# A change to a kernel

A Trainium2 kernel in raw Bass. Each change is traced through the code before it is run; then its result is given, and at the end why.

## The inputs

From the reference program:

~~~python
D_MODEL = 1024
BATCH = 1
SEQ = 256
DEPTH = 2
N_HEADS = 16
HEAD_DIM = D_MODEL // N_HEADS
MOBA_BLOCK = 256
MOBA_TOPK = 3
Q_CHUNK = 32
ROPE_THETA = 10000.0
RWKV_HEAD = 64
RWKV_HEADS = D_MODEL // RWKV_HEAD
DECAY_LORA = 64
AAA_LORA = 64
GATE_LORA = 128
LNX_EPS = 64e-5
D_FF = ((8 * D_MODEL // 3 + 127) // 128) * 128
CONV_WIDTH = 3
N_MIXERS = 2
N_ATTN_LAYERS = (DEPTH + N_MIXERS - 1) // N_MIXERS
N_RWKV_LAYERS = DEPTH // N_MIXERS
RMS_EPS = 1e-6
_first_inputs = first_inputs
_narrow_inputs = first_inputs
CHUNK = 64
Q_BLOCK = 128
MEM_LEN = 256
ROPE_THETA_2 = 500000.0
LN_EPS = 1e-5
DEEPNORM_ALPHA = (2.0 * DEPTH) ** 0.25
DEEPNORM_BETA = (8.0 * DEPTH) ** -0.25
DIFF_HEADS = 8
DIFF_HEAD_DIM = 64
DIFF_ROPE_DIM = DIFF_HEAD_DIM // 4
MLA_HEADS = 8
MLA_Q_RANK = 256
MLA_KV_RANK = 256
MLA_ROPE_DIM = 32
MLA_NOPE_DIM = 96
MLA_V_DIM = 128
IDX_HEADS = 16
IDX_DIM = 64
IDX_ROPE_DIM = IDX_DIM // 4
IDX_TOPK_MAX = 256
MEM_HEADS = 4
N_GROUPS = 4
EXPERTS_PER_GROUP = 4
def setup_inputs(seed=0):
    out = dict(first_inputs(seed))
    for name, value in second_inputs(seed + 1).items():
        if name != "x":
            out[name + "_2"] = value
    return out
def setup_inputs(seed=0):
    import zlib
    import numpy as np
    out = dict(_drawn_inputs(seed))
    spreads = {}
    factors = {'a_lambda_2': 8.0,
     'a_subln_g_2': 8.0,
     'b_q_norm_g_2': 8.0,
     'b_kv_norm_g_2': 8.0,
     'moe_b_group_2': 8.0,
     'moe_b_expert_2': 8.0}
    for name, (base, spread) in spreads.items():
        noise = np.random.default_rng([zlib.crc32(name.encode()), seed]).standard_normal(out[name].shape)
        drawn = base * np.exp(spread * noise) if base else spread * noise
        out[name] = jnp.asarray(drawn.astype(out[name].dtype))
    for name, factor in factors.items():
        out[name] = (out[name] * factor).astype(out[name].dtype)
    return out
~~~

## The kernel

This version passes the check below. Parts that the changes do not touch are left out, as marked.

~~~python
import math
from collections import namedtuple
from contextlib import ExitStack, contextmanager, nullcontext
import numpy as np
import concourse.bass as bass
from concourse import mybir
F32 = mybir.dt.float32
F32R = mybir.dt.float32r
I32 = mybir.dt.int32
ALU = mybir.AluOpType
ACT = mybir.ActivationFunctionType
AX = mybir.AxisListType.X
P = 128
# ... lines 14 to 19 left out
FT = F_FF // P
FU = FT // 2
N_EXPERTS, N_GROUPS, PER_GROUP, EXPERT_FF = 16, 4, 4, 512
EU = N_EXPERTS * EXPERT_FF // (2 * P)
# ... lines 24 to 32 left out
ALPHA = 4.0 ** 0.25
# ... lines 34 to 57 left out
        self.sem, self.base, self.count = sem, 0, 0
    def up(self, step=1, runs=1):
        self.count += step * runs
        return self.sem
    def at(self, n):
        return self.base + n
def build_program(nc, d, out):
    with ExitStack() as ctx:
# ... lines 66 to 71 left out
        ident = sb("ident", [P, P])
# ... lines 73 to 100 left out
        ps = ctx.enter_context(nc.psum_tensor("ps", [P, 8, 512], F32))
        def bank(b):
            return ps[:, b, :]
# ... lines 104 to 116 left out
        def sig(name):
            if name not in signals:
                signals[name] = Signal(ctx.enter_context(nc.semaphore(name)))
            return signals[name]
        end, running, open_block = {}, [], ExitStack()
# ... lines 122 to 132 left out
        def until(s, n=None):
            return s.sem, s.count if n is None else s.at(n)
# ... lines 135 to 185 left out
        def down_arrived(pe, j):
            a = max(a for a in moe_at if a <= j)
            pe.wait_ge(loaded_down[j % SLOTS].sem, 16 * ((moe_at.index(a) * EU + j - a) // SLOTS + 1))
# ... lines 189 to 193 left out
        bn, mv = stat[:, 8:32].rearrange("p (t c s) -> p t c s", t=T, c=2), stat[:, 32:36].rearrange("p (t s) -> p t s", t=T)
        unscaled = []
        def row_stats(dve, t, c):
            return dve.bn_stats(bn[:, t, c, :], h[:, t, c * 512:(c + 1) * 512])
        def add_residual(dve, t, c, scale, product):
            x = h[:, t, c * 512:(c + 1) * 512]
            link(dve, "dve_step", dve.scalar_tensor_tensor(x, x, scale, product, ALU.mult, ALU.add))
            row_stats(dve, t, c).then_inc(sig("dve_step").up(), 1)
# ... lines 202 to 206 left out
                    link(dve, "dve_step", dve.tensor_tensor(h[:, t, :], h[:, t, :], rows[:, 0, :], ALU.mult))
# ... lines 208 to 210 left out
                        link(dve, "dve_step", dve.tensor_tensor(h[:, t, :], h[:, t, :], rows[:, 1, :], ALU.add))
# ... lines 212 to 220 left out
        def mean_squares(dve, x, first):
# ... lines 222 to 227 left out
            else:
                dve.wait_ge(*until(sig("dve_step")))
# ... lines 230 to 236 left out
                link(dve, "dve_step", dve.tensor_tensor(ms, mean, mean, ALU.mult))
# ... lines 238 to 258 left out
        def norm_act(act, norm):
# ... lines 260 to 265 left out
            for c in row_halves():
                if norm.kind == "ln":
                    ins = act.activation(h[:, 1, c], h[:, 1, c], ACT.Identity, bias=shift[:, 1:2], scale=rstd[:, 1:2])
                else:
                    ins = act.activation(norm.src[:, 1, c], h[:, 1, c], ACT.Copy, scale=rstd[:, 1:2])
                ins.then_inc(ready.up(), 1)
        def norm_pe(pe, norm, place, after):
            ready, tp = [sig("normed_dve"), sig("normed_act")], sig("transposed")
            for k in range(KD):
                for t in range(T):
                    if norm.kind != "rows" and k % 4 == 0:
                        pe.wait_ge(ready[t].sem, ready[t].at(k // 4 + 1))
                    if norm.kind == "rows" and t == 0:
                        for x in {0: ("early_rows", "act"), 2: ("rows", "dve")}.get(k, ()):
                            pe.wait_ge(*end[x])
                    ins = pe.transpose(place(k)[:, t * P:(t + 1) * P], norm.src[:, t, k * P:(k + 1) * P], ident[:])
# ... lines 282 to 290 left out
        def from_rows(x, scale=None):
            return Norm("rows", scale, None, x, False)
        def norm_x_act(act, norm, xs, k):
            tp, made, high, split = sig("transposed"), sig("x_made"), sig("x_high"), sig("x_split")
            if norm.kind == "ln":
                for m in ((0, 1) if k == 0 else (k + 1,)):
                    if m < KD:
                        act.wait_ge(tp.sem, tp.at(split_turned(m)))
                        act.activation(xT[:, m, :], split_place(m), ACT.Identity, bias=norm.bias[:, m:m + 1], scale=norm.gain[:, m:m + 1]).then_inc(made.up(), 1)
                act.wait_ge(made.sem, made.at(k + 1))
                act.copy(xs[0][:, k, :], xT[:, k, :]).then_inc(high.up(), 1)
# ... lines 302 to 305 left out
            if norm.gain is None:
                act.copy(xs[0][:, k, :], split_place(k)).then_inc(high.up(), 1)
            else:
                act.activation(xs[0][:, k, :], split_place(k), ACT.Copy, scale=gain_of(norm, k)).then_inc(high.up(), 1)
# ... lines 310 to 323 left out
        def norm(kind, gain, bias=None, z=None):
# ... lines 325 to 327 left out
            with new_block() as block:
                tp, from_act, from_dve = sig("transposed"), sig("x_from_act"), sig("x_from_dve")
                @block.scalar
                def _(act):
                    norm_act(act, norm)
                    for k in (0, 1, 4, 5):
                        act.wait_ge(tp.sem, tp.at((k | 1) + 1))
                        if bias is None:
                            act.activation(xT[:, k, :], place(k), ACT.Copy, scale=gain[:, k:k + 1]).then_inc(from_act.up(), 1)
                        else:
                            act.activation(xT[:, k, :], place(k), ACT.Identity, bias=bias[:, k:k + 1], scale=gain[:, k:k + 1]).then_inc(from_act.up(), 1)
# ... lines 339 to 349 left out
                def _(pe):
                    fill(pe, 3, end["bank"])
                    norm_pe(pe, norm, place, {1: 2, 3: 2, 5: 2, 7: 2})
                    fill(pe, 4)
            end.update(act=until(from_act), dve=until(from_dve))
            if kind != "rms":
                unscaled.append(bias is not None)
        def norm_out(store):
            with new_block() as block:
# ... lines 359 to 362 left out
                    act.wait_ge(ms_ready.sem, ms_ready.at(1))
                    act.activation(std, ms, ACT.Sqrt).then_inc(root.up(), 1)
                @block.vector
# ... lines 366 to 371 stand in the diff
                    dve.wait_ge(centred.sem, centred.at(1))
                    dve.wait_ge(inv_ready.sem, inv_ready.at(1))
                    dve.scalar_tensor_tensor(h[:, 0, :], h[:, 0, :], rstd[:, 0:1], rows[:, 1, :], ALU.mult, ALU.add).then_inc(done.up(), 1)
                    for f, c in enumerate(row_halves()):
                        dve.scalar_tensor_tensor(h[:, 1, c], h[:, 1, c], mean[:, 1:2], rows[:, 0, c], ALU.subtract, ALU.mult).then_inc(centred.up(), 1)
                    for f, c in enumerate(row_halves()):
# ... lines 378 to 380 left out
                def _(sp):
                    stored = sig("stored")
                    for n, (t, c) in enumerate([(0, slice(0, D))] + [(1, c) for c in row_halves()]):
# ... lines 384 to 386 left out
        def transpose_all(pairs, scale=None, late=False):
            with new_block() as block:
                tp, free = sig("transposed"), [sig("act_evacuated"), sig("dve_evacuated")]
                jobs = [(s, o, t, f) for f in range(2) for s, o in pairs for t in range(T)]
                @block.tensor
                def _(pe):
                    pe.wait_ge(*end["turned"])
                    for n, (s, o, t, f) in enumerate(jobs):
                        if n == (0 if late else 4):
                            pe.wait_ge(*end["act"])
                        for k in range(4):
                            c = (4 * f + k) * P
                            last = pe.transpose(bank((n + 4) % 8)[:, k * P:(k + 1) * P], s[:, t, c:c + P], ident[:])
# ... lines 400 to 402 left out
                def evacuate(e):
                    def body(eng):
                        for n, (s, o, t, f) in enumerate(jobs):
# ... lines 406 to 410 left out
                            if e == 0:
                                ins = eng.copy(q, i) if scale is None else eng.activation(q, i, ACT.Copy, scale=scale)
                            else:
                                ins = eng.tensor_copy(q, i) if scale is None else eng.tensor_scalar(q, i, scale, None, ALU.mult)
# ... lines 415 to 418 left out
            end.update(pe=until(tp), act=until(free[0]), dve=until(free[1]))
            opened_by = [[until(free[e], n) for e in range(2)] for n in (2, 3, 4)]
            end.update(zip(("first_scores", "second_scores", "first_turns"), opened_by))
        def rope(dve, x, heads, dh, at, rot, cos, sin, tmp):
# ... lines 423 to 430 left out
            link(dve, "dve_step", dve.tensor_tensor(b[:, :, half:rot], v[:, :, 0:half], wide(sin[:, half:rot]), ALU.mult))
            return dve.tensor_tensor(v, a, b, ALU.add)
        PART = 1024
        def split_act(act, high, x, ready):
            act.copy(high, x).then_inc(ready.up(), 1)
        def split_dve(dve, low, x, high):
            return dve.tensor_tensor(low, x, high.bitcast(F32), ALU.subtract)
        def three(pe, out, a, b, start, stop):
            for n, (x, y) in enumerate(((0, 0), (0, 1), (1, 0))):
                last = pe.matmul(out, a[x], b[y], start=start and n == 0, stop=stop and n == 2, skip_group_check=True)
# ... lines 441 to 451 left out
        def split_projection(block, j0, units, src, xs, ws, act_evac, dve_evac, act_first=None, act_between=None, dve_between=None, norm=None, kept=False):
# ... lines 453 to 461 left out
            def _(act):
# ... lines 463 to 473 left out
                if "pe" in end and not kept:
                    act.wait_ge(*end["pe"])
# ... lines 476 to 536 left out
        def project(units, dest=None, src=None, rotary=None, residual=None, row_src=(), loads_due=None, norm=None, act_aside=None, dve_aside=None, kept=None):
            src = xT if src is None else src
            j0 = next_unit(units)
            with nullcontext(kept) if kept else split_operands(BUFS, COLS) as (xs, ws), new_block() as block:
# ... lines 541 to 571 left out
                def act_evac(act, u):
                    if residual is not None and u == units - 1:
                        load_root(act)
                    if residual is None:
                        act.wait_ge(used.sem, used.at(KD * (u + 1)))
                        for t in range(T):
                            act.copy(dest(u, t), bank(T * (u % 2) + t)).then_inc(evac.up(), 1)
# ... lines 579 to 608 left out
        def project_features(src, dst, units=2, act_aside=None, dve_aside=None, norm=None, operands=None):
            j0 = next_unit(units)
            with nullcontext(operands) if operands else split_operands(BUFS, COLS) as (xs, ws), new_block() as block:
# ... lines 612 to 624 left out
                def act_evac(act, u):
                    act.wait_ge(used.sem, used.at(KD * (u + 1)))
                    for n in range(2):
                        o = dst[:, 4 * u + 2 * n:4 * u + 2 * n + 2, :]
                        act.copy(o, bank(2 * (u % 2) + n).rearrange("p (m s) -> p m s", m=2)).then_inc(evac.up(), 1)
# ... lines 630 to 650 left out
        def attention(maps, q, k, v, dv, o, scale, masked, work, diff=False, halves=False):
# ... lines 652 to 661 left out
            with new_block() as block:
# ... lines 663 to 699 left out
                def _(dve):
                    if masked:
                        dve.wait_ge(mask_in.sem, mask_in.count)
                        dve.wait_ge(*until(sig("dve_step")))
                    for i in range(maps + MIX):
                        if i < maps:
# ... lines 706 to 709 left out
                            for t in range(T):
# ... lines 711 to 714 left out
                                else:
                                    dve.tensor_scalar(s_sb[:, b, c], bank(s_bank[i % ns])[:, c], scale, None, ALU.mult).then_inc(s_out.up(), 1)
# ... lines 717 to 726 left out
                                link(dve, "dve_step", dve.tensor_scalar(rs[:, b, :], rs[:, b, :], nlam[:], None, ALU.mult))
# ... lines 728 to 738 left out
                def _(act):
                    for i in range(maps + TURN):
                        if i >= TURN:
# ... lines 742 to 746 left out
                            act.copy(pT[:, m % 2, 0:n, :], bank(p_bank[m % 2])[:, 0:total].rearrange("p (c s) -> p c s", c=n)).then_inc(pT_ready.up(), 1)
                        if i < maps:
# ... lines 749 to 751 left out
                            for t in range(T):
# ... lines 753 to 755 left out
                                act.activation(x, x, ACT.Exp, bias=nmax[:, b, t:t + 1], scale=-1.0 if masked else 1.0, accum_out=sums[:, b, t:t + 1]).then_inc(p_ready.up(), 1)
# ... lines 757 to 761 left out
        with new_block() as block:
# ... lines 763 to 768 left out
            def _(act):
                act.dma_start(ident[:], d["ident"]).then_inc(ident_in.up(16), 16)
# ... lines 771 to 849 left out
        def ffn_stage(n_units, layer, norm, row_src=(), ahead=()):
# ... lines 851 to 854 left out
            with ExitStack() as space:
# ... lines 856 to 873 left out
                with new_block() as block:
                    x_ready, high, split, used = (sig(x) for x in ("x_split", "weights_high", "weights_split", "chunk_used"))
                    biased, conv_ready, act_ready, hid_made, hid_high, hid_ready = (sig(x) for x in ("gate_biased", "conv_ready", "gate_active", "hidden_made", "hidden_high", "hidden_ready"))
                    rows_in, ahead_in, summed = sig("rows_loaded"), sig("ahead_loaded"), sig("rows_finished")
# ... lines 878 to 880 left out
                    def _(pe):
# ... lines 882 to 907 left out
                        for t in range(T):
                            for n in range(2):
                                for c in (4, 5):
                                    mm = quarter(n_units - 1, c, t, n)
                                mm.then_inc(summed.up(), 1)
                        fill(pe, 4, 0)
                    @block.scalar
                    def _(act):
# ... lines 916 to 922 left out
                        act.wait_ge(*end["pe"])
# ... lines 924 to 929 left out
                        for u in range(n_units + 1):
                            b = u % 2
                            if u < n_units:
# ... lines 933 to 942 left out
                                for f in range(2):
                                    ft = 2 * u + f
                                    act.activation(conv[:, b, f, :], g[:, f, :], ACT.Identity, bias=col("conv_b", layer * FT + ft),
                                                   scale=col("conv_w", (layer * 3 + 2) * FT + ft)).then_inc(biased.up(), 1)
# ... lines 947 to 959 left out
                    def _(dve):
# ... lines 961 to 994 left out
                        for t in range(T):
                            for c in range(2):
                                dve.wait_ge(summed.sem, summed.at(2 * t + c + 1))
# ... lines 998 to 1014 left out
        def rwkv():
# ... lines 1016 to 1049 left out
            with new_block() as block:
# ... lines 1051 to 1057 left out
                def _(dve):
                    def step(ins):
                        link(dve, "dve_step", ins)
                    for x in ("act", "dve"):
                        dve.wait_ge(*end[x])
                    link(dve, "dve_step", dve.tensor_tensor(xx[:, :, 1:SEQ], xT[:, :, 0:SEQ - 1], xT[:, :, 1:SEQ], ALU.subtract))
                    link(dve, "dve_step", dve.tensor_scalar(xx[:, :, 0:1], xT[:, :, 0:1], -1.0, None, ALU.mult))
# ... lines 1065 to 1131 left out
                    def up(n, wo, hid):
                        for f in range(4):
                            pe.wait_ge(evac.sem, evac.at(n + f - 3))
                            for m in range(2):
                                c = (2 * f + m) * P
                                last = pe.matmul(bank((n + f) % 4)[:, m * SEQ:(m + 1) * SEQ], wo[:, c:c + P], hid, start=True, stop=True)
                            last.then_inc(mm.up(), 1)
# ... lines 1139 to 1189 left out
                def _(act):
# ... lines 1191 to 1207 left out
                    def copy_features(dst, n, f):
                        act.copy(dst[:, 2 * f:2 * f + 2, :], product(n + f).rearrange("p (m s) -> p m s", m=2)).then_inc(evac.up(), 1)
# ... lines 1210 to 1228 left out
                    act.activation(scratch, cum, ACT.Exp, scale=DECAY).then_inc(exp_ready.up(), 1)
                    act.wait_ge(diff_ready.sem, diff_ready.at(1))
                    act.wait_ge(exp_ready.sem, exp_ready.at(1))
                    act.activation(cum, cum, ACT.Exp, scale=-DECAY).then_inc(exp_ready.up(), 1)
                    act.activation(sgm, sgm, ACT.Exp, scale=DECAY).then_inc(exp_ready.up(), 1)
# ... lines 1234 to 1277 left out
            with new_block(apart=True) as block:
# ... lines 1279 to 1432 left out
                def _(act):
# ... lines 1434 to 1450 left out
                    for c in range(NCH):
                        for f in range(2 if c + 1 < NCH else 0):
                            wait(act, "bk_turned", 2 * c + f + 1)
                            act.copy(BKt[:, 4 * f:4 * f + 4, :], bank(NT_BANK + f).rearrange("p (m s) -> p m s", m=4)).then_inc(n["bk_copied"].up(), 1)
                        wait(act, "rhs_ready", c + 1)
                        act.copy(R[half(0)], by_pair(bank(VY)[0:64, :])).then_inc(n["rhs_copied0"].up(), 1)
                        wait(act, "u_ready", c + 1)
                        for g in range(2):
                            act.copy(UV[half(g), c, g, :, :], by_pair(bank(STEP_BANK)[half(g), :])).then_inc(n["u_copied"].up(), 1)
# ... lines 1460 to 1463 left out
                        for g in range(2):
                            act.copy(by_pair(Y)[half(1 - g)], by_pair(bank(VY + g)[half(1 - g), :])).then_inc(n["y_copied"].up(), 1)
# ... lines 1466 to 1584 left out
            end.update(pe=until(out_done), dve=until(sig("dve_step")), bank=6)
# ... lines 1586 to 1593 left out
        def final_norm_dve(dve, q):
            if q == 0:
                mean_squares(dve, "rms", False)
            if q == 2:
                root, rows_in = sig("row_root"), sig("rows_loaded")
                dve.wait_ge(root.sem, root.at(1))
                link(dve, "dve_step", dve.reciprocal(rstd, std))
# ... lines 1601 to 1608 left out
        def differential():
# ... lines 1610 to 1618 left out
            with new_block() as block:
# ... lines 1620 to 1624 left out
                def _(act):
                    act.wait_ge(*end["dve"])
# ... lines 1627 to 1631 left out
                def _(dve):
                    for t in range(T):
                        dve.wait_ge(sq.sem, sq.at(t + 1))
                        ins = dve.tensor_reduce(stat[:, 8 * t:8 * t + 8], tok(2)[:, t, :].rearrange("p (a f) -> p a f", f=P), AX, ALU.add)
                        ins.then_inc(sig("dve_step").up(), 1)
                    dve.wait_ge(*until(sig("dve_step")))
                    dve.tensor_scalar(stat[:, 0:16], stat[:, 0:16], 1.0 / P, LN_EPS, ALU.mult, ALU.add).then_inc(ms.up(), 1)
                    link(dve, "dve_step", dve.tensor_scalar(stat[:, 48:49], col("subln", 0), 1.0 - LAMBDA_INIT, None, ALU.mult))
                    dve.wait_ge(root.sem, root.at(1))
                    link(dve, "dve_step", dve.reciprocal(stat[:, 32:48], stat[:, 16:32]))
                    for f in range(2):
                        x = o.rearrange("p t (a f) -> p t a f", f=P)[:, :, 4 * f:4 * f + 4, :]
                        r = stat[:, 32:48].rearrange("p (t a o) -> p t a o", t=T, o=1)[:, :, 4 * f:4 * f + 4, :]
                        dve.tensor_tensor(x, x, r.broadcast_to([P, T, 4, P]), ALU.mult).then_inc(sig("dve_step").up(), 1)
                        end[("early_rows", "rows")[f]] = until(sig("dve_step"))
            end.update(dve=end["rows"], act=until(sig("row_root")))
            project(2, residual=ALPHA, row_src=(d["ln_g"][0], d["ln_b"][0]), norm=from_rows(o, stat[:, 48:49]))
        def cross_attention(layer):
# ... lines 1650 to 1654 left out
            project(2, residual=ALPHA, row_src=(d["ln_g"][3 * layer + 1], d["ln_b"][3 * layer + 1]), norm=from_rows(o))
        def mixture(layer, gain, shift, store=None):
# ... lines 1657 to 1674 left out
            gsum, dm, de, den = w[:, 136:138], w[:, 138:140], w[:, 140:142], w[:, 142:144]
            w1, w2, tmp = w[:, 144:146], w[:, 146:148], w[:, 148:156].rearrange("p (t n) -> p t n", t=T)
            comb = stat[:, 64:96].rearrange("p (t g e) -> p t g e", t=T, g=4)
# ... lines 1678 to 1683 stand in the diff
            xs = [wide[:, b * BLK:(b + 1) * BLK].rearrange("p (k s) -> p k s", k=KD) for b in range(2)]
            y_high, y_low, sw = split_rows[:, 0:512], split_rows[:, 512:1024], split_rows[:, 1024:2048].rearrange("p (e s) -> p e s", e=4)
            sg, hid_tok, slot_weight = w[:, 1152:1408], w[:, 1408:1664], w[:, 1664:1680]
# ... lines 1687 to 1692 stand in the diff
            j0 = next_unit(EU)
            moe_i = moe_at.index(j0)
            steps = EU // EPG
# ... lines 1696 to 1703 left out
            with new_block() as block:
                got, mm, e_in, e_out = sig("small_loaded"), sig("product_ready"), sig("max_ready"), sig("exps_ready")
                chosen, placed, known, high = sig("experts_chosen"), sig("tokens_placed"), sig("overflow_known"), sig("tokens_high")
                low, from_act, from_dve = sig("tokens_low"), sig("x_from_act"), sig("x_from_dve")
                gu, dn, summed, scaled, rows_in = sig("gate_up_done"), sig("down_done"), sig("experts_summed"), sig("rows_scaled"), sig("rows_loaded")
# ... lines 1709 to 1714 stand in the diff
                    "first_gathered", "first_copied_act", "first_copied_dve", "places_weighted", "aside_done", "aside_copied", "silu_done",
                    "expert_hidden_made", "hidden_turned", "hidden_copied", "outputs_copied"))
                def runs(eng, body):
# ... lines 1718 to 1726 left out
                def at(i, u):
                    return i * EPG + u
# ... lines 1729 to 1738 left out
                def scale(dve):
                    unscaled[:] = scale_bias
                    scale_rows(dve)
                    dve.tensor_copy(stat[:, 40:41], stat[:, 36:37]).then_inc(scaled.up(), 1)
                def load_rows(act):
                    act.wait_ge(scaled.sem, scaled.at(1))
                    for n, r in enumerate(row_src):
# ... lines 1746 to 1751 left out
                def _(pe):
                    fill(pe, 3, end["bank"])
                    norm_pe(pe, own_norm, turned_rows, {1: 2, 3: 2, 5: 2, 7: 2})
                    for n, (k, copied, count) in enumerate([(0, from_act, 1), (2, from_dve, 1), (1, from_act, 2), (3, from_dve, 2),
                                                            (4, from_act, 3), (6, from_dve, 3), (5, from_act, 4), (7, from_dve, 4)]):
                        pe.wait_ge(copied.sem, copied.at(count))
                        wide_r = 32 if k < 4 else ROUTE
                        last = pe.matmul(bank(5)[32 * (k % 4):32 * (k % 4) + wide_r, 0:SEQ], col("route", (layer * KD + k) * ROUTE, wide_r), xT[:, k, :],
                                         start=(k < 4), stop=(k >= 4), skip_group_check=True)
# ... lines 1761 to 1770 left out
                    pe.matmul(bank(1)[:, 0:n], tri, s0, start=True, stop=True)
                    for o, a in ((n, tri), (2 * n, ones)):
                        pe.matmul(bank(1)[:, o:o + n], a, s1, start=True, stop=False)
# ... lines 1774 to 1779 stand in the diff
                            for f in range(2):
                                for k in range(4):
                                    last = pe.transpose(bank(2 * t + f)[:, k * P:(k + 1) * P], h[:, t, (4 * f + k) * P:(4 * f + k + 1) * P], ident[:])
                        last.then_inc(turned.up(), 1)
                        pe.wait_ge(x_made.sem, x_made.at(1))
                        for e in range(N_EXPERTS):
                            if e >= 8 and e % 2 == 0:
                                pe.wait_ge(weights_in.sem, weights_in.at(e // 2 - 3))
                            for t in range(T):
                                c = comb[:, t, e // 4, e % 4:e % 4 + 1].broadcast_to([P, P])
                                last = pe.matmul(bank((e // 2) % 4)[:, ((e % 2) * T + t) * P:((e % 2) * T + t + 1) * P], c, ident[:], start=True, stop=True)
# ... lines 1791 to 1793 left out
                        def down(i, u, r):
                            s = (j0 + u) % SLOTS
                            pe.wait_ge(dense_hid.sem, dense_hid.at(at(i, u) + 1))
                            pe.wait_ge(loaded_down[s].sem, i * 16 * (EPG // SLOTS) + 16 * (moe_i * EU // SLOTS + u // SLOTS + 1))
                            wd = down_weights(j0 + u)
                            for t in range(T):
                                for c in range(2):
                                    for f in range(2):
                                        last = pe.matmul(bank(4 + 2 * t + c), hid[:, u % 2, f, t * P:(t + 1) * P], wd[:, f, c * 512:(c + 1) * 512],
                                                         start=(start(i) and u == 0 and f == 0), stop=False, skip_group_check=True)
                            last.then_inc(dn.up(1, r), 1)
                        def body(i, u, r):
# ... lines 1806 to 1815 left out
                            last.then_inc(gu.up(1, r), 1)
                            if u > 0:
                                down(i, u - 1, r)
                            elif not start(i):
# ... lines 1820 to 1826 stand in the diff
                            for t in range(T):
                                for x in range(2):
                                    last = pe.matmul(o, parts_h[x][:, t, k * P:(k + 1) * P], put[:, t * D + q * QUAD:t * D + (q + 1) * QUAD],
                                                     start=(t == 0 and x == 0), stop=(t == T - 1 and x == 1), skip_group_check=True)
                            return last
                        def gate_up(n):
# ... lines 1833 to 1836 left out
                            for k in range(KD):
                                if n == 0 and k % 2 == 0:
                                    copied = (x_act, x_dve)[k // 2 % 2]
                                    pe.wait_ge(copied.sem, copied.at(k // 4 + 1))
                                for g in range(2):
                                    last = pe.matmul(bank(0)[g * SLOTS_E:(g + 1) * SLOTS_E, 0:2 * P], x[:, k, e * SLOTS_E:(e + 1) * SLOTS_E], wg[:, g, k, :],
                                                     start=(k == 0), stop=(k == KD - 1), skip_group_check=True)
                            last.then_inc(gu.up(), 1)
                        def scatter(e, done=None):
                            pe.wait_ge(aside_out.sem, aside_out.at(aside(e // 2 * 4)))
                            pe.wait_ge(y_split.sem, y_split.at(e + 1))
                            for t in range(T):
                                for n, y in enumerate((y_high, y_low)):
                                    for c in range(2):
                                        half = slice(c * SLOTS_E, (c + 1) * SLOTS_E)
                                        last = pe.matmul(bank(4 + 2 * t + c), sw[half, e % 4, t * P:(t + 1) * P], y[half, :],
                                                         start=(e == 0 and n == 0), stop=(e == N_EXPERTS - 1 and n == 1), skip_group_check=True)
                                        if done is not None and n:
                                            last.then_inc(done.up(), 1)
                        def down(n):
# ... lines 1857 to 1859 left out
                            for f in range(2):
                                for c in range(2):
                                    last = pe.matmul(bank(2)[c * SLOTS_E:(c + 1) * SLOTS_E, :], hids[:, f, :], wd[:, f, c * 512:(c + 1) * 512],
                                                     start=(n % 2 == 0 and f == 0), stop=(n % 2 == 1 and f == 1), skip_group_check=True)
                            last.then_inc(dn.up(), 1)
                        def work_aside(n):
# ... lines 1866 to 1870 left out
                            if sw_at(n):
                                e0 = 4 * q + u // 2
                                pe.wait_ge(put_weighted.sem, put_weighted.at(1 if q == 0 else 2))
                                for e in (e0, e0 + 1):
                                    for t in range(T):
                                        at = ((e - e0) * T + t) * P
                                        for c in range(2):
                                            last = pe.matmul(bank(3)[c * SLOTS_E:(c + 1) * SLOTS_E, at:at + P], put_w[:, t * D + e * SLOTS_E:t * D + (e + 1) * SLOTS_E], ident[:],
                                                             start=True, stop=True, skip_group_check=True)
# ... lines 1880 to 1885 left out
                        def turn(n):
                            pe.wait_ge(hid_made.sem, hid_made.at(n + 1))
                            up = slice(SLOTS_E, 2 * SLOTS_E)
                            for f in range(2):
                                last = pe.transpose(bank(1)[:, f * SLOTS_E:(f + 1) * SLOTS_E], hid_tok[up, f * P:(f + 1) * P], ident[up, up])
# ... lines 1891 to 1897 left out
                        for n in range(EU):
                            gate_up(n)
                            if n % 2 and n >= 3:
                                scatter((n - 3) // 2)
# ... lines 1902 to 1907 stand in the diff
                    either(pe, dense, sparse)
                @block.scalar
                def _(act):
                    norm_act(act, own_norm)
                    tp, halves_in = sig("transposed"), [sig("normed_dve"), sig("normed_act")]
                    for k in (0, 1, 4, 5):
                        act.wait_ge(tp.sem, tp.at((k | 1) + 1))
                        act.activation(xT[:, k, :], turned_rows(k), ACT.Identity, bias=shift[:, k:k + 1], scale=gain[:, k:k + 1]).then_inc(from_act.up(), 1)
                    for t in range(T):
                        act.wait_ge(halves_in[t].sem, halves_in[t].at(2))
                        act.copy(parts_h[0][:, t, :], h[:, t, :]).then_inc(high.up(), 1)
                    act.wait_ge(e_in.sem, e_in.at(1))
# ... lines 1920 to 1925 stand in the diff
                        for t in range(T):
                            for f in range(2):
                                ins = act.copy(xT[:, 4 * f:4 * f + 4, t * P:(t + 1) * P], bank(2 * t + f).rearrange("p (k s) -> p k s", k=4))
                        ins.then_inc(x_made.up(), 1)
                        for n in range(PAIRS):
                            act.wait_ge(weights_out.sem, weights_out.at(n + 1))
                            act.copy(rowsE[:, 2 * n:2 * n + 2, :], bank(n % 4).rearrange("p (e s) -> p e s", e=2)).then_inc(weights_in.up(), 1)
# ... lines 1933 to 1940 left out
                    def sparse():
                        def input_rows(b, q, k, at):
                            return act.activation(xs[q % 2][:, k, :], bank(b)[:, at * QUAD:(at + 1) * QUAD], ACT.Identity, bias=shift[:, k:k + 1], scale=gain[:, k:k + 1])
                        def weighted_high(e):
                            act.wait_ge(dn.sem, dn.at(2 * e + 2))
                            act.wait_ge(aside_out.sem, aside_out.at(aside(e // 2 * 4)))
                            act.activation(y_high, bank(2), ACT.Copy, scale=slot_weight[:, e:e + 1]).then_inc(y_copied.up(), 1)
# ... lines 1948 to 1952 left out
                        for n in range(EU):
# ... lines 1954 to 1963 left out
                                ins.then_inc(aside_out.up(), 1)
                            if n == 16:
                                load_rows(act)
# ... lines 1967 to 1972 stand in the diff
                        link(dve, "dve_step", ins)
                    def w4(x):
                        return x.rearrange("p (t o) -> p t o", o=1).broadcast_to([P, T, 4])
# ... lines 1976 to 2038 left out
                    def dense():
                        scale(dve)
# ... lines 2041 to 2052 left out
                    def sparse():
# ... lines 2054 to 2067 left out
                        for n in range(EU):
# ... lines 2069 to 2077 left out
                            dve.tensor_copy(hids, bank(1)[:, 0:2 * SLOTS_E].rearrange("p (f s) -> p f s", f=2)).then_inc(hid_ready.up(), 1)
                            if n and n % 2 == 0:
                                weighted_low(n // 2 - 1)
                            if n == 9:
                                scale(dve)
                        weighted_low(N_EXPERTS - 1)
# ... lines 2084 to 2090 stand in the diff
                pos["issued"] = last_load
                @block.sync
                def _(sp):
                    sp.wait_ge(*end["pe"])
# ... lines 2095 to 2097 left out
                    for n in range(SLOTS, EU + 1):
                        if n < EU:
                            sp.wait_ge(gu.sem, gu.at(n - SLOTS + 1))
                            load_gate_up(sp, j0 + n)
                        if n > SLOTS:
                            sp.wait_ge(dn.sem, dn.at(n - SLOTS))
# ... lines 2104 to 2110 stand in the diff
            if store is None:
                norm("ln", *ln_cols(3 * layer + 2))
            else:
                norm_out(store)
        def sparse_mla():
# ... lines 2116 to 2122 left out
            with new_block() as block:
                mm, ev, dv = sig("product_ready"), sig("act_evacuated"), sig("dve_evacuated")
                sq, ms, root, ready, tp = sig("row_stats"), sig("mean_square"), sig("row_root"), sig("normed"), sig("transposed")
# ... lines 2126 to 2128 left out
                def _(pe):
                    for x in ("act", "dve"):
                        pe.wait_ge(*end[x])
# ... lines 2132 to 2139 left out
                    for t in range(T):
                        pe.wait_ge(ready.sem, ready.at(t + 1))
                        for k in range(4):
                            last = pe.transpose(bank(4 + t)[:, k * P:(k + 1) * P], cin[:, t, k * P:(k + 1) * P], ident[:])
                        last.then_inc(tp.up(), 1)
                    pe.wait_ge(ready.sem, ready.at(T + 1))
                    for a in range(2):
                        for t in range(T):
                            last = pe.transpose(bank(6)[:, (a * T + t) * P:(a * T + t + 1) * P], kpad[:, t, a, :], ident[:])
                    last.then_inc(tp.up(), 1)
                @block.scalar
                def _(act):
                    for t in range(T):
                        for c in range(2):
                            act.wait_ge(mm.sem, mm.at(2 * t + c + 1))
                            act.copy(cin[:, t, halves[c]:halves[c + 1]], bank(2 * t + c)[:, 0:B_IN // 2]).then_inc(ev.up(), 1)
# ... lines 2156 to 2162 left out
                    for hd in range(KD):
                        act.copy(kT[96:128, hd, :], bank(6)[96:128, 0:SEQ])
                    act.copy(kiT, bank(6)[:, SEQ:2 * SEQ]).then_inc(ev.up(), 1)
                @block.vector
                def _(dve):
                    def step(ins):
                        link(dve, "dve_step", ins)
# ... lines 2170 to 2191 left out
                    for t in range(T):
                        dve.wait_ge(tp.sem, tp.at(t + 1))
                        for a, g in enumerate(("q_norm", "kv_norm")):
# ... lines 2195 to 2197 left out
            end.update(act=until(ev), dve=until(dv))
            j0 = next_unit(2)
            with new_block() as block:
                mm, ev = sig("product_ready"), sig("act_evacuated")
                @block.tensor
                def _(pe):
                    n = 0
                    pe.wait_ge(*end["dve"])
                    arrived(pe, j0)
                    w = ring[:, j0 % SLOTS, 0:4096].rearrange("p (a k n) -> p a k n", a=2, k=2)
                    for a in range(2):
                        for c in range(2):
                            for t in range(T):
                                if n == 6:
                                    pe.wait_ge(*end["act"])
# ... lines 2213 to 2238 left out
                def _(act):
                    n = 0
                    for a in (q_tok, qi_tok):
                        for c in range(2):
                            for t in range(T):
                                act.wait_ge(mm.sem, mm.at(n + 1))
                                act.copy(a[:, t, c * 512:(c + 1) * 512], bank(n % 8)).then_inc(ev.up(), 1)
                                n += 1
                    for hd in range(0, KD, 2):
                        act.wait_ge(mm.sem, mm.at(n + 1))
                        act.copy(kT[0:96, hd:hd + 2, :], bank(n % 8)[0:96, :].rearrange("p (a s) -> p a s", a=2)).then_inc(ev.up(), 1)
                        n += 1
                    for c in range(2):
                        for t in range(T):
                            act.wait_ge(mm.sem, mm.at(n + 1))
                            act.copy(v_tok[:, t, c * 512:(c + 1) * 512], bank(n % 8)).then_inc(ev.up(), 1)
# ... lines 2255 to 2270 left out
            with new_block() as block:
                mm, ev, summed = sig("product_ready"), sig("act_evacuated"), [sig("early_scores_summed"), sig("late_scores_summed")]
# ... lines 2273 to 2275 left out
                def _(pe):
                    for x in ("act", "dve"):
                        pe.wait_ge(*end[x])
# ... lines 2279 to 2287 left out
                def _(act):
                    for i in range(IDX_HEADS):
                        act.wait_ge(mm.sem, mm.at(i + 1))
                        if i >= 4:
                            for t in range(T):
                                act.wait_ge(summed[t].sem, summed[t].at(i - 3))
                        act.activation(relus[:, i % 4, 0:P + SEQ], bank(i % 4)[:, 0:P + SEQ], ACT.Relu).then_inc(ev.up(), 1)
                @block.vector
                def _(dve):
                    w0 = Q_RANK + KV_RANK + MLA_ROPE + IDX_DIM
                    for i in range(IDX_HEADS):
                        dve.wait_ge(ev.sem, ev.at(i + 1))
                        for t, (lo, hi) in enumerate(SUM):
                            wi = cin[:, t, w0 + i:w0 + i + 1]
                            if i == 0:
                                dve.tensor_scalar(score[:, lo:hi], relus[:, 0, lo:hi], wi, None, ALU.mult).then_inc(summed[t].up(), 1)
                            else:
                                dve.wait_ge(summed[t].sem, summed[t].at(i))
                                dve.scalar_tensor_tensor(score[:, lo:hi], relus[:, i % 4, lo:hi], wi, score[:, lo:hi], ALU.mult, ALU.add).then_inc(summed[t].up(), 1)
                    for t, (lo, hi) in enumerate(SUM):
                        dve.wait_ge(summed[t].sem, summed[t].at(IDX_HEADS))
# ... lines 2309 to 2318 left out
                    for t, (lo, hi) in enumerate(SUM):
                        dve.tensor_scalar(mask[:, t, 0:hi - lo], left[:, lo:hi], TAKEN / 2, MASKED, ALU.is_gt, ALU.mult).then_inc(sig("dve_step").up(), 1)
# ... lines 2321 to 2367 left out
    before, upto = (s_ < t_).astype(f), (s_ <= t_).astype(f)
# ... lines 2369 to 2416 left out
~~~

## The check

Each version is built for the chip and then run in the instruction-level simulator with its race detector on. The run must end, and the outputs must be finite and agree with the reference within bounds. A version can fail by a data race, a semaphore race, a deadlock, NaN or inf, wrong values, a read of memory that it has not written, or a refusal by the build. The simulator fills memory that was never written with NaN and refuses most reads of bytes that still belong to an earlier tile.

## Change 1, to the kernel above

~~~diff
--- before.py
+++ after.py
@@ -366,6 +366,7 @@
                 def _(dve):
                     mean_squares(dve, "ln", False)
                     dve.wait_ge(rows_in.sem, rows_in.base)
+                    dve.wait_ge(*end["act"])
                     dve.scalar_tensor_tensor(h[:, 0, :], h[:, 0, :], mean[:, 0:1], rows[:, 0, :], ALU.subtract, ALU.mult).then_inc(centred.up(), 1)
                     dve.wait_ge(root.sem, root.at(1))
                     dve.reciprocal(rstd, std).then_inc(inv_ready.up(), 1)
@@ -1678,6 +1679,7 @@
             bias, rank = w[:, 192:212], w[:, 212:216]
             sel, place = w[:, 224:256].rearrange("p (t g e) -> p t g e", t=T, g=4), w[:, 256:288]
             gather4, parted = stat[:, 96:96 + ROUTE], w[:, 1792:2048]
+            alpha = w[:, 288:288 + P]
             tri, ones, slot_no = w[:, 512:512 + P], w[:, 640:640 + P], w[:, 768:768 + SLOTS_E]
             hids = w[:, 1024:1152].rearrange("p (f s) -> p f s", f=2)
             put_w = blk(2)
@@ -1687,6 +1689,7 @@
             QUAD = 4 * SLOTS_E
             UQ = EU // N_GROUPS
             QUARTERS = [(t, c) for t in range(T) for c in range(2)]
+            RESIDUAL_AT = EU - 1 - len(QUARTERS)
             rowsE = wide.rearrange("p (e s) -> p e s", e=N_EXPERTS)
             hid = blk(2)[:, 0:1024].rearrange("p (b f s) -> p b f s", b=2, f=2)
             act_out = blk(2)[:, 1024:2048].rearrange("p (b f s) -> p b f s", b=2, f=2)
@@ -1709,6 +1712,7 @@
                 turned, x_made, weights_out, weights_in, act_ready, weighted, dense_hid = (sig(f"{x}{layer}") for x in (
                     "rows_turned", "input_made", "weight_rows_ready", "weight_rows_copied", "dense_gate_active", "gate_weighted", "dense_hidden"))
                 placed_late = sig(f"late_placed{layer}")
+                alpha_ready, rows_out = sig("probs_ready"), sig("act_evacuated")
                 logits_in = sig("scores_copied")
                 y_split = sig(f"outputs_split{layer}")
                 first_out, x_act, x_dve, put_weighted, aside_done, aside_out, silu_done, hid_made, hid_turned, hid_ready, y_copied = (sig(f"{x}{layer}") for x in (
@@ -1774,6 +1778,10 @@
                         last = pe.matmul(bank(1)[:, o:o + n], ones, s0, start=False, stop=True)
                     last.then_inc(mm.up(), 1)
                     fill(pe, 2)
+                    def add_rows(t, c):
+                        pe.wait_ge(scaled.sem, scaled.at(1))
+                        pe.wait_ge(alpha_ready.sem, alpha_ready.at(1))
+                        return pe.matmul(bank(4 + 2 * t + c), alpha, h[:, t, c * 512:(c + 1) * 512], start=False, stop=False, skip_group_check=True)
                     def dense():
                         pe.wait_ge(scaled.sem, scaled.at(1))
                         for t in range(T):
@@ -1820,7 +1828,8 @@
                                 down(i - 1, EPG - 1, r)
                         runs(pe, body)
                         down(steps - 1, EPG - 1, 1)
-                        pe.matmul(bank(0)[:, 0:P], ident[:], ident[:], start=True, stop=True).then_inc(summed.up(4), 4)
+                        for t, c in QUARTERS:
+                            add_rows(t, c).then_inc(summed.up(), 1)
                     def sparse():
                         def gather(b, q, k, at):
                             o = bank(b)[:, at * QUAD:(at + 1) * QUAD]
@@ -1902,6 +1911,8 @@
                             if n:
                                 down(n - 1)
                             work_aside(n)
+                            if RESIDUAL_AT <= n < RESIDUAL_AT + len(QUARTERS):
+                                add_rows(*QUARTERS[n - RESIDUAL_AT])
                             turn(n)
                         down(EU - 1)
                         scatter(N_EXPERTS - 1, summed)
@@ -1920,6 +1931,7 @@
                     act.activation(gexp, gexp, ACT.Exp).then_inc(e_out.up(), 1)
                     act.wait_ge(e_in.sem, e_in.at(2))
                     act.activation(de, dm, ACT.Exp).then_inc(e_out.up(), 1)
+                    act.activation(alpha, ident[:], ACT.Copy, scale=ALPHA).then_inc(alpha_ready.up(), 1)
                     act.activation(stat[:, 41:42], ident[:, 0:1], ACT.Silu)
                     def dense():
                         act.wait_ge(turned.sem, turned.at(1))
@@ -1967,6 +1979,9 @@
                         weighted_high(N_EXPERTS - 1)
                         load_root(act)
                     either(act, dense, sparse)
+                    for n, (t, c) in enumerate(QUARTERS):
+                        act.wait_ge(summed.sem, summed.at(n + 1))
+                        act.copy(h[:, t, c * 512:(c + 1) * 512], bank(4 + 2 * t + c)).then_inc(rows_out.up(), 1)
                 @block.vector
                 def _(dve):
                     def step(ins):
@@ -2084,7 +2099,7 @@
                     either(dve, dense, sparse)
                     for n, (t, c) in enumerate(QUARTERS):
                         dve.wait_ge(summed.sem, summed.at(n + 1))
-                        add_residual(dve, t, c, ALPHA, bank(4 + 2 * t + c))
+                        dve.bn_stats(bn[:, t, c, :], bank(4 + 2 * t + c)).then_inc(sig("dve_step").up(), 1)
                 for n in range(EU):
                     release[j0 + n] = dn.sem, dn.base + n + 1
                 last_load = min(j0 + EU + SLOTS, len(loads))
@@ -2104,7 +2119,7 @@
                             load_down(sp, j0 + n - 1)
                     for j in range(j0 + EU, last_load):
                         load(sp, j)
-            end.update(pe=until(summed), dve=until(sig("dve_step")), bank=0)
+            end.update(pe=until(summed), dve=until(sig("dve_step")), act=until(rows_out), bank=0)
             space.close()
             open_part()
             open_part()
~~~

### Trace

**Step 1. The diff, hunk by hunk.**
- `norm_out`, DVE: adds `dve.wait_ge(*end["act"])` before the first read of `h[:, 0, :]`.
- `mixture`: names `alpha = w[:, 288:416]`, SBUF.
- Adds `RESIDUAL_AT = EU - 1 - len(QUARTERS)`.
- Adds `alpha_ready` (`probs_ready`) and `rows_out` (`act_evacuated`).
- PE: defines `add_rows(t, c)`, an accumulating matmul into bank 4+2t+c that reads `alpha` and `h`.
- PE dense: the dummy matmul with `summed.up(4), 4` becomes four `add_rows`, each +1.
- PE sparse: one `add_rows` per trip at four trips.
- ACT: writes `alpha`. After the branch it copies banks 4 to 7 into `h` and increments `rows_out`.
- DVE: `add_residual` is replaced by `bn_stats` straight from banks 4 to 7.
- `end` gains `act=until(rows_out)`.

**Step 2. Trips and accumulation.** `EU = 16 * 512 // 256 = 32`, so `RESIDUAL_AT = 27`, and trips 27, 28, 29 and 30 serve (0,0), (0,1), (1,0), (1,1), banks 4, 5, 6, 7. Are those banks already open? `scatter((n - 3) // 2)` first runs at n=3 with e=0 and `start=(e == 0 and n == 0)`, over 512 columns and 128 output partitions. Every `has_written` bit of the bank is therefore set by n=27. `add_rows` has `start=False`, so it adds. At n=29 `scatter(13)` comes before `add_rows(1, 0)`; at n=31 there is `scatter(14)`, and after the loop `scatter(15, summed)`. Nothing restarts a bank. In dense, `down` starts each bank once, at `start(i) and u == 0 and f == 0`, and `add_rows` follows the last `down`. The sum is closed in both branches.

**Step 3. Value of the residual.** `alpha` is `Copy(ident * ALPHA)`, a scaled identity. Stationary `alpha` against moving `h[:, t, c*512:...]` gives `alpha.T @ h = ALPHA * h`, 128 by 512, exactly one bank. The removed code computed `x * ALPHA + product` with the same `h`. Is `h` already scaled? `add_rows` waits `scaled.at(1)`, raised by the `tensor_copy` after `scale_rows(dve)`; in sparse that call sits at DVE trip 9. The value agrees.

**Step 4. Who writes `alpha`, and is it ready?** ACT: `act.activation(alpha, ident[:], ACT.Copy, scale=ALPHA).then_inc(alpha_ready.up(), 1)`, outside both branches; PE waits `alpha_ready.at(1)`. Columns 288 to 416 lie after `place` (256:288) and before `tri` (512). Lines 1657 to 1673 are left out, so a name there in that range cannot be excluded; no printed name overlaps. The operands are SBUF to SBUF on ACT and SBUF to PE, both legal.

**Step 5. Counts of `summed`.** Sparse: `scatter(15, summed)` increments only where n is 1, for t in 2 and c in 2, which is 4. Dense: four `add_rows`, each +1, so 4, where the old dummy gave 4 at once. ACT and DVE both wait for 1, 2, 3, 4, and QUARTERS has the same (t, c) order as the scatter loop. No count is short, so no deadlock appears here.

**Step 6. Does the ACT write of `h` overtake a PE read?** Sparse: `add_rows` carries no increment, but `summed` is raised by later matmuls on PE, and the Trainium skill's TensorE page states that matmuls start and end in program order. Dense: each increment is on the matmul that reads that same quarter of `h`. DVE's earlier scaling of `h` reaches ACT through `scaled`, PE, then `summed`. Closed.

**Step 7. Readers of the new `h`.** In `norm_out`, DVE's first subtract does not follow `root`, and the added `dve.wait_ge(*end["act"])` covers it: `until(rows_out)` includes all four copies. In `norm("ln")`, the printed ACT half uses `shift` and `rstd`, so it runs after a root made on ACT behind the copies. The DVE half is in lines left out, and its waits are not printed.

**Step 8. Two readers of one bank.** ACT now runs:
`act.wait_ge(summed.sem, summed.at(n + 1))`
`act.copy(h[:, t, ...], bank(4 + 2 * t + c))`.
DVE runs:
`dve.wait_ge(summed.sem, summed.at(n + 1))`
`dve.bn_stats(bn[:, t, c, :], bank(4 + 2 * t + c))`.
First trip: both wait for 1 and both read bank 4, all 128 partitions and 512 columns. Middle trip n=2: both wait for 3 and read bank 6. Last, n=3: both wait for 4 and read bank 7. Does anything put one after the other? `rows_out` is raised by ACT and not waited on by DVE in this block; the `dve_step` raised by `bn_stats` is not waited on by ACT here. Each waits on PE only.

Two reads are harmless as data in most memories. PSUM is different: the Trainium skill's PSUM page says that ScalarE and VectorE on the same bank and quadrant at once raise `PSUM_COLLISION`, reads against reads included, with wrong data for the readers, and that the hardware does not arbitrate. Both engines become eligible on the same increment, and each needs hundreds of cycles for 512 columns, so overlap is close to forced unless one engine lags. The suspicion stays open as a fault.

**Step 9. Was this present before the change?** The removed `add_residual` made DVE the only printed reader of banks 4 to 7 after `summed`; its `bn_stats` read `h` in SBUF. Elsewhere ACT takes k = 0, 1, 4, 5 of the turned rows, leaving the other pairs, and `weighted_high` is the only printed reader of bank 2. The double read is new.

**Step 10. Remaining places.** `bn_stats` takes one PSUM tensor of 512 fp32, as wide as before. The next block's first PE fill goes to bank 0, away from 4 to 7. `rows_out` and `alpha_ready` are raised by ACT alone in the printed lines of this block. No space is added.

**Step 11. Weighing.** Arithmetic, counts and the ordering of `h` hold where the lines are printed. The outstanding fault is the unordered pair of step 8: ACT copy and DVE `bn_stats` on one PSUM bank after the same wait, for all four quarters and in either branch. The uncertainty is whether the checker counts two reads of a bank as a conflict. The forecast is that it reports a PSUM bank conflict at bank 4, before any value is compared.

Verdict before the run: it fails with a data race (chance of passing: 42 in 100).

### Result

The version failed with a data race.

~~~text
PsumBankConflict: PSUM bank conflict (core 0): Activation READ(ps) and the earlier DVE READ(ps) both use PSUM bank 4, partitions 0-31, and nothing orders them: the earlier instruction is DVE instruction #1426 and engine Activation is only synchronized with DVE instructions through #1425.
Prior Instruction I-14125 : DVE BNStats wait:S[experts_summed]>=1 out=[dt.float32@stat_set+8:[[128, 128], [1, 6]]] in=[dt.float32@ps_set+2048:[[4096, 128], [1, 512]]]  update:S[dve_step]++1
Current Instruction I-13694 : ACT TensorCopy wait:S[experts_summed]>=1 out=[dt.float32@h_set:[[2048, 128], [1, 512]]] in=[dt.float32@ps_set+2048:[[4096, 128], [1, 512]]]  update:S[act_evacuated]++1
~~~

## Trying a fix

Step 8 found this: the message's ACT `TensorCopy` and DVE `BNStats`, DVE instruction #1426, both read bank 4 after only `experts_summed` >= 1. A repair must order each pair; waiting on `rows_out` in DVE also puts later DVE work behind the copies.

~~~diff
--- before.py
+++ after.py
@@ -2100,4 +2100,5 @@
                     for n, (t, c) in enumerate(QUARTERS):
                         dve.wait_ge(summed.sem, summed.at(n + 1))
+                        dve.wait_ge(rows_out.sem, rows_out.at(n + 1))
                         dve.bn_stats(bn[:, t, c, :], bank(4 + 2 * t + c)).then_inc(sig("dve_step").up(), 1)
                 for n in range(EU):
~~~

DVE reads each of banks 4 to 7 only after ACT's copy of that bank completes. ACT's copies wait on PE's `summed`, never on these statistics, so no wait cycle appears. The fourth `rows_out` wait also places the following norm behind all writes of `h`. The remaining risk is a left-out line that also raises `act_evacuated`, or an overlap of `alpha` that the conflict hid; both look unlikely. Chance of passing: 84 in 100.

The patched version passed the check.

The run confirms that one order per bank is enough, with no deadlock and no wrong values; the patched version was not run on a chip. The patch cures the fault. It rules out only the overlap of the two reads of one bank, and ACT may still copy a later bank during DVE's `bn_stats`. The forecast's doubt about `act_evacuated` concerns left-out lines, and the added `end["act"]` wait was not tested alone.

## Why change 1 failed

The deciding rule stands on the Trainium skill's PSUM page: two engines may not access one bank and quadrant at once, reads against reads included. That page says the hardware raises an error and colliding readers mostly get wrong data, so on a chip the two reads would go wrong too where they overlap (not run). Before the change, `add_residual` read the bank on DVE, and its `bn_stats` then read `h` in SBUF.

The trace in hindsight. The forecast was right, and step 8 decided it. The doubt left open in step 11, whether the checker counts two reads of a bank as a conflict, is settled: it does.

Step 9 is false in one aside: "`weighted_high` is the only printed reader of bank 2". The dense branch on ACT also reads it, in `bank(2 * t + f)` at t=1, f=0.

Step 4 could not exclude a name in the left-out lines, and the patched version keeps that `alpha`. Step 7 left the DVE half of `norm("ln")` open; in the patched version DVE passes the fourth `rows_out` wait before that norm, so its reads of `h` follow all four copies.

To carry over. When a change makes a second engine access a PSUM bank and quadrant that another engine also accesses, at the same bytes or not, check that a wait, or a chain of waits, orders each such pair. A shared wait on the producer does not order them, and two reads that overlap in time collide as well.
